# A change to a kernel

A Trainium2 kernel in raw Bass. Each change is traced through the code before it is run; then its result is given, and at the end why.

## The inputs

From the reference program:

~~~python
D_MODEL = 1024
BATCH = 1
SEQ = 1024
DEPTH = 2
GRID_W = 64
CTX_LEN = 256
Q_BLOCK = 128
ROPE_BASE = 10000.0
RMS_EPS = 1e-6
LN_EPS = 1e-5
MLA_HEADS = 8
MLA_Q_LORA = 384
MLA_KV_LORA = 256
MLA_NOPE = 64
MLA_ROPE = 32
MLA_V = 64
MLA_QK = MLA_NOPE + MLA_ROPE
MLA_SCALE = MLA_QK ** -0.5
HEAD_DIM = 64
GQA_HEADS = 8
GQA_KV_HEADS = 2
GQA_GROUP = GQA_HEADS // GQA_KV_HEADS
GQA_SCALE = HEAD_DIM ** -0.5
MIX_WIDTH = MLA_HEADS * MLA_V + GQA_HEADS * HEAD_DIM
IN_SPLITS = (MLA_Q_LORA,
             MLA_Q_LORA + MLA_KV_LORA,
             MLA_Q_LORA + MLA_KV_LORA + MLA_ROPE,
             MLA_Q_LORA + MLA_KV_LORA + MLA_ROPE + GQA_HEADS * HEAD_DIM,
             MLA_Q_LORA + MLA_KV_LORA + MLA_ROPE + (GQA_HEADS + GQA_KV_HEADS) * HEAD_DIM)
IN_COLS = MLA_Q_LORA + MLA_KV_LORA + MLA_ROPE + (GQA_HEADS + 2 * GQA_KV_HEADS) * HEAD_DIM
N_GROUPS = 4
EXPERTS_PER_GROUP = 8
N_EXPERTS = N_GROUPS * EXPERTS_PER_GROUP
TOP_K = 2
D_FF_EXPERT = 512
MOE_BLOCK = 128
def setup_inputs(seed: int = 0) -> dict:
    key = jax.random.key(seed)
    ks = jax.random.split(key, 26)
    f32 = jnp.float32
    L, D = DEPTH, D_MODEL
    def nrm(k, shape, scale):
        return jax.random.normal(k, shape, f32) * scale
    return {
        "x": nrm(ks[0], (BATCH, SEQ, D), 1.0),
        "c": nrm(ks[1], (BATCH, D), 1.0),
        "ctx": nrm(ks[2], (BATCH, CTX_LEN, D), 1.0),
        "c_ctx": nrm(ks[3], (D,), 1.0),
        "w_ada": nrm(ks[4], (L, D, 6 * D), D ** -0.5),
        "b_ada": nrm(ks[5], (L, 6 * D), 0.02),
        "w_in": nrm(ks[6], (L, D, IN_COLS), D ** -0.5),
        "g_q_a": 1.0 + nrm(ks[7], (L, MLA_Q_LORA), 0.02),
        "w_q_b": nrm(ks[8], (L, MLA_Q_LORA, MLA_HEADS * MLA_QK), MLA_Q_LORA ** -0.5),
        "g_kv_a": 1.0 + nrm(ks[9], (L, MLA_KV_LORA), 0.02),
        "w_kv_b": nrm(ks[10], (L, MLA_KV_LORA, MLA_HEADS * (MLA_NOPE + MLA_V)), MLA_KV_LORA ** -0.5),
        "g_gqa_q": 1.0 + nrm(ks[11], (L, HEAD_DIM), 0.02),
        "g_gqa_k": 1.0 + nrm(ks[12], (L, HEAD_DIM), 0.02),
        "w_o": nrm(ks[13], (L, MIX_WIDTH, D), MIX_WIDTH ** -0.5 * BETA),
        "ln1_g": 1.0 + nrm(ks[14], (L, D), 0.02),
        "ln1_b": nrm(ks[15], (L, D), 0.02),
        "w_router_grp": nrm(ks[16], (L, D, N_GROUPS), D ** -0.5),
        "b_router_grp": nrm(ks[17], (L, N_GROUPS), 0.01),
        "w_router_exp": nrm(ks[18], (L, D, N_EXPERTS), D ** -0.5),
        "b_router_exp": nrm(ks[19], (L, N_EXPERTS), 0.01),
        "w_gate": nrm(ks[20], (L, N_EXPERTS, D, D_FF_EXPERT), D ** -0.5),
        "w_up": nrm(ks[21], (L, N_EXPERTS, D, D_FF_EXPERT), D ** -0.5),
        "w_down": nrm(ks[22], (L, N_EXPERTS, D_FF_EXPERT, D), D_FF_EXPERT ** -0.5 * BETA),
        "ln2_g": 1.0 + nrm(ks[23], (L, D), 0.02),
        "ln2_b": nrm(ks[24], (L, D), 0.02),
    }
def setup_inputs(seed=0):
    import zlib
    import numpy as np
    out = dict(_drawn_inputs(seed))
    spreads = {}
    factors = {'ctx': 4.284,
     'g_q_a': 8.0,
     'g_kv_a': 8.0,
     'g_gqa_q': 8.0,
     'g_gqa_k': 8.0,
     'b_router_grp': 8.0,
     'b_router_exp': 6.266}
    for name, (base, spread) in spreads.items():
        noise = np.random.default_rng([zlib.crc32(name.encode()), seed]).standard_normal(out[name].shape)
        drawn = base * np.exp(spread * noise) if base else spread * noise
        out[name] = __import__('jax').numpy.asarray(drawn.astype(out[name].dtype))
    for name, factor in factors.items():
        out[name] = (out[name] * factor).astype(out[name].dtype)
    return out
~~~

## The kernel

This version passes the check below. Parts that the changes do not touch are left out, as marked.

~~~python
import numpy as np
import concourse.bass as bass
from concourse import mybir
from contextlib import ExitStack, contextmanager
F32 = mybir.dt.float32
I32 = mybir.dt.int32
F32R = mybir.dt.float32r
ALU = mybir.AluOpType
ACT = mybir.ActivationFunctionType
AX = mybir.AxisListType
P = 128
D = 1024
SEQ = 1024
CTX = 256
DEPTH = 2
KC = D // P
CT = CTX // P
LT = SEQ // P
NT = CT + LT
# ... lines 20 to 24 left out
QK = NOPE + ROPE
MLA_SCALE = QK ** -0.5
H_GQA, H_KV, HD = 8, 2, 64
# ... lines 28 to 34 left out
NGRP, PER, NE, TOPK, FF = 4, 8, 32, 2, 512
ALPHA = (2.0 * DEPTH) ** 0.25
# ... lines 37 to 39 left out
AD_N, AD_Q, AD_K, AD_BUF = 1024, 256, 2, 4
# ... lines 41 to 45 left out
        self.eng, self.sem, self.base, self.n = eng, sem, 0, 0
    def start(self, base):
        self.base, self.n = base, 0
# ... lines 49 to 52 left out
    def link(self, ins):
        self.eng.wait_ge(self.sem, self.step(ins) + 1)
@contextmanager
def semaphores(nc):
# ... lines 57 to 60 left out
            nc.sync.sem_inc(got[-1], start)
        return got[-1]
# ... lines 63 to 69 stand in the diff
    with ExitStack() as cx:
        new_semaphore = cx.enter_context(semaphores(nc))
        def sb(name, shape, dt=F32):
            return cx.enter_context(nc.sbuf_tensor(f"{name}{layer}", shape, dt))
        def sem(name, start=1):
            return new_semaphore(f"{name}{layer}", start)
# ... lines 76 to 82 left out
        xt = sb("xt", [P, D])
# ... lines 84 to 110 left out
        if first_layer:
# ... lines 112 to 115 left out
            adp = cx.enter_context(nc.psum_tensor(f"adp{layer}", [P, 512], F32))
            ad_full = [sem(f"ad_w_full{q}_", 0) for q in range(AD_BUF)]
# ... lines 118 to 123 stand in the diff
        z_full, z_out = sem("z_full"), sem("z_out")
        z_act, norm_in, norm_out, qa_ready = sem("z_act"), sem("norm_in"), sem("norm_out"), sem("qa_ready")
# ... lines 126 to 131 left out
        TG = 12
        NST = 7
        NPREP = 64 if first_layer else 128
        def ad_piece(step, q):
            at = step * AD_N
# ... lines 137 to 139 left out
        def _(sp):
# ... lines 141 to 161 left out
            if first_layer:
                sp.wait_ge(ad_out, AD_STEPS + 1)
                ada = S["ada"].rearrange("s (i j n) -> s i j n", j=4, n=AD_Q)
                for j in range(4):
                    sp.dma_start(ada[:, :, j, :], ad_row[32 * j:32 * j + 2, :, :]).then_inc(ad_stored, 16)
                sp.wait_ge(ad_stored, 65)
# ... lines 168 to 173 stand in the diff
                nc.gpsimd.memset(ad_silu[:, :, :], 0.0).then_inc(ad_clear, 1)
                nc.gpsimd.memset(ad_row[:, :, :], 0.0).then_inc(row_clear, 1)
                pool.wait_ge(row_clear, 2)
                bias = A["b_ada"].rearrange("l n -> (l n)").rearrange("(i j n) -> j i n", j=4, n=AD_Q)
                for j in range(4):
                    pool.dma_start(ad_row[32 * j:32 * j + 2, :, :], bias[j].partition_broadcast(2)).then_inc(ad_bias, 16)
# ... lines 180 to 182 left out
            with nc.allow_non_contiguous_dma(reason="a few thousand column entries"):
                if not first_layer:
                    for s in range(2):
                        for n, part in enumerate((0, 1)):
                            o = layer * 6 * D + part * D
                            pool.dma_start(mod[:, s, n, :], S["ada"][s, o:o + D].rearrange("(a p) -> p a", p=P)).then_inc(prep, 16)
                pool.dma_start(g_col[:, 0:3], A["g_q_a"][layer].rearrange("(a p) -> p a", p=P)).then_inc(prep, 16)
                pool.dma_start(g_col[:, 3:5], A["g_kv_a"][layer].rearrange("(a p) -> p a", p=P)).then_inc(prep, 16)
            pool.dma_start(r_a[:, 0, :], A["g_gqa_q"][layer].partition_broadcast(P)).then_inc(prep, 16)
            pool.dma_start(r_a[:, 1, :], A["g_gqa_k"][layer].partition_broadcast(P)).then_inc(prep, 16)
            def norm(t):
                pool.wait_ge(norm_in, t + 2)
                pool.wait_ge(act_step, 2 * t + 3)
                nc.gpsimd.tensor_tensor(ms[:, :], ms[:, :], C["eps"][:, 0:2 + G_ALL], ALU.add).then_inc(eps_added, 1)
# ... lines 197 to 204 stand in the diff
                        pool.wait_ge(ad_used, AD_BUF * (step - 1) + q + 2)
# ... lines 206 to 208 left out
                rows = S["xb"].rearrange("(b p) n -> p b n", p=P)
# ... lines 210 to 220 left out
        def _(act):
            def part_a1(t, g):
                act.wait_ge(t_full, g + 2)
                act.wait_ge(z_full, 3 * t + 1)
                for k in range(4):
                    ins = nc.scalar.activation(hT[:, k, :], tp[0][:, k, :], ACT.Identity,
                                               bias=modt[:, bass.ds(t, 1), 0, k:k + 1].rearrange("p a b -> p (a b)"),
                                               scale=modt[:, bass.ds(t, 1), 1, k:k + 1].rearrange("p a b -> p (a b)"))
                ins.then_inc(freed[0], 1)
            def load_x(t):
                if first_layer:
                    src = A["ctx"][0] if isinstance(t, int) and t < CT else A["x"][0]
                    at = t if isinstance(t, int) and t < CT else t - CT
                else:
# ... lines 235 to 240 stand in the diff
                act.wait_ge(z_act, t + 2)
                act.wait_ge(z_out, 2 * t + 2)
                nc.scalar.activation(junk[:, 0:QLORA], z[:, 0:QLORA], ACT.Square, scale=QLORA ** -0.5,
                                     accum_out=ms[:, 0:1]).then_inc(act_step, 1)
                act.wait_ge(act_step, 2 * t + 2)
                nc.scalar.activation(junk[:, 0:KVLORA], z[:, QLORA:Z_KR], ACT.Square, scale=KVLORA ** -0.5,
                                     accum_out=ms[:, 1:2]).then_inc(act_step, 1)
                act.wait_ge(norm_out, t + 2)
                nc.scalar.activation(qa[:, 0:3, :].rearrange("p a n -> p (a n)"), z[:, 0:QLORA], ACT.Copy,
                                     scale=rstd[:, 0:1])
                nc.scalar.activation(qa[:, 3:5, :].rearrange("p a n -> p (a n)"), z[:, QLORA:Z_KR], ACT.Copy,
                                     scale=rstd[:, 1:2]).then_inc(qa_ready, 1)
            def part_b1(t, g):
                act.wait_ge(t_full, g + 4)
                act.wait_ge(up_full, 4 * t + 1)
                nc.scalar.activation(qaT[:, 0:3, :], tp[0][:, 0:3, :], ACT.Copy).then_inc(freed[0], 1)
                for n in range(2):
                    act.wait_ge(up_full, 4 * t + n + 2)
                    nc.scalar.activation(q_tok[:, 4 * n:4 * n + 4, :], up[:, n, 0:4 * QK].rearrange("p (h d) -> p h d", h=4),
                                         ACT.Copy, scale=MLA_SCALE).then_inc(up_act, 1)
                act.wait_ge(up_full, 4 * t + 4)
                kv = up[:, 0, :].rearrange("p (h d) -> p h d", h=4)
                nc.scalar.activation(k_tok[:, 0:4, 0:NOPE], kv[:, :, 0:NOPE], ACT.Copy)
                act.wait_ge(q_stored, 16 * NST * t + 1)
                nc.scalar.activation(v[:, 0:4 * VD].rearrange("p (h d) -> p h d", h=4),
                                     kv[:, :, NOPE:NOPE + VD], ACT.Copy).then_inc(up_act, 1)
                act.wait_ge(dve_step, PRE + A2 + 6 + t * (A2 + B1) + 1)
                nc.scalar.activation(gq2[:, :, 0, :], g_tok[:, 0:H_GQA, :], ACT.Copy)
                nc.scalar.activation(gk2[:, 0, :, :, :], g_tok[:, H_GQA:G_ALL, :].unsqueeze(2).to_broadcast([P, H_KV, 2, HD]),
                                     ACT.Copy).then_inc(g_hi, 1)
            def part_b2(t, g):
                act.wait_ge(q_stored, 16 * NST * t + 1)
                for n, dst in enumerate((kT, kT, qT, qT)):
                    act.wait_ge(t_full, g + 5 + n + 1)
                    h0 = 4 * (n % 2)
                    nc.scalar.activation(dst[0][:, h0:h0 + 4, :], tp[n % 2][0:QK, :, :], ACT.Copy).then_inc(hi_done, 1)
                act.wait_ge(t_full, g + 10)
                nc.scalar.activation(gqT[:, 0:4, :], tp[0][:, :, :], ACT.Copy).then_inc(freed[0], 1)
                act.wait_ge(t_full, g + 12)
                nc.scalar.activation(gkT[:, 0:2, :], tp[0][:, 0:2, :], ACT.Copy).then_inc(freed[0], 1)
            if first_layer:
# ... lines 282 to 288 stand in the diff
                nc.scalar.activation(ad_silu[:, :, 0:2].rearrange("p a s -> p s a"), ad_c[:, :, :], ACT.Silu).then_inc(silu_done, 1)
                act.wait_ge(mod_taken, 2)
            else:
# ... lines 292 to 313 stand in the diff
        @block.vector
        def _(dve):
            ch = Chain(dve, dve_step)
            def turn(dst, src, heads, half, table, tile):
                w = 4 * half
                cos = table[:, bass.ds(tile, 1), 0, :].to_broadcast([P, heads, w])
                sin = table[:, bass.ds(tile, 1), 1, :].to_broadcast([P, heads, w])
# ... lines 321 to 329 left out
            def part_a1(t, g):
                dve.wait_ge(t_full, g + 3)
                dve.wait_ge(z_full, 3 * t + 1)
                for k in range(4, KC):
                    ins = nc.vector.tensor_scalar(hT[:, k, :], tp[1][:, k - 4, :],
                                                  modt[:, bass.ds(t, 1), 1, k:k + 1].rearrange("p a b -> p (a b)"),
# ... lines 336 to 346 stand in the diff
                dve.wait_ge(up_full, 4 * t + 5)
                kv = up[:, 1, :].rearrange("p (h d) -> p h d", h=4)
                nc.vector.tensor_copy(k_tok[:, 4:8, 0:NOPE], kv[:, :, 0:NOPE])
                dve.wait_ge(q_stored, 16 * NST * t + 1)
                nc.vector.tensor_copy(v[:, 4 * VD:8 * VD].rearrange("p (h d) -> p h d", h=4),
                                      kv[:, :, NOPE:NOPE + VD]).then_inc(up_dve, 1)
                ch.step(nc.vector.tensor_copy(v[:, 8 * VD:10 * VD], vg[:, :]))
                dve.wait_ge(g_hi, t + 2)
                ch.step(nc.vector.tensor_tensor(gq2[:, :, 1, :], g_tok[:, 0:H_GQA, :], gq2[:, :, 0, :].bitcast(F32), ALU.subtract))
                ch.step(nc.vector.tensor_tensor(gk2[:, 1, :, :, :], g_tok[:, H_GQA:G_ALL, :].unsqueeze(2).to_broadcast([P, H_KV, 2, HD]),
# ... lines 357 to 363 stand in the diff
                dve.wait_ge(z_out, 2 * t + 3)
                zg = z[:, Z_G:Z_V].rearrange("p (h d) -> p h d", d=HD)
                ch.link(nc.vector.scalar_tensor_tensor(sq[:, :, :], zg, 1.0 / HD, zg, ALU.mult, ALU.mult))
# ... lines 367 to 372 stand in the diff
                ch.link(nc.vector.tensor_tensor(gn[:, :, :], gn[:, :, :], g_row[:, :, :], ALU.mult))
            def part_b2(t, g):
                dve.wait_ge(q_stored, 16 * NST * t + 1)
                for n, dst in enumerate((kT, kT, qT, qT)):
# ... lines 377 to 380 left out
                dve.wait_ge(t_full, g + 11)
# ... lines 382 to 387 stand in the diff
                dve.wait_ge(ad_used, AD_BUF * (step + 1) + 1)
                row = ad_row[:, bass.ds(step, 1), :].rearrange("p a n -> p (a n)")
                nc.vector.tensor_tensor(row, adp[:, 0:AD_Q], row, ALU.add).then_inc(ad_out, 1)
            if first_layer:
# ... lines 392 to 402 left out
            ch.step(nc.vector.tensor_scalar(modt[:, :, 1, :], modt[:, :, 1, :], 1.0, None, ALU.add))
# ... lines 404 to 409 stand in the diff
                ch.step(nc.vector.tensor_scalar(w_q[:, k, :], w_q[:, k, :], g_col[:, k:k + 1], None, ALU.mult))
            for k in range(2):
                ch.step(nc.vector.tensor_scalar(w_kv[:, k, :], w_kv[:, k, :], g_col[:, 3 + k:4 + k], None, ALU.mult))
# ... lines 413 to 428 stand in the diff
            part_b2(NT - 1, 2 + TG * (NT - 1) - 2)
        @block.tensor
        def _(pe):
            ident = C["ident"]
# ... lines 433 to 439 stand in the diff
                        ins = nc.tensor.transpose(tp[b][:, k, :], xt[:, bass.ts(4 * b + k, P)], ident[:, :])
                    ins.then_inc(t_full, 1)
            def groups(jobs, taken, between=None):
                for n, job in enumerate(jobs):
# ... lines 444 to 464 left out
            def part_b1(t, taken):
                pe.wait_ge(qa_ready, t + 2)
                groups([[(qa[:, k, :], P) for k in range(3)], [(qa[:, k, :], P) for k in (3, 4)]], taken)
# ... lines 468 to 535 left out
def attention(nc, S, C, layer):
    G0 = H_MLA // 2
    first_layer = layer < DEPTH - 1
# ... lines 539 to 546 left out
    PT, QR, RC = 8, 5, P
# ... lines 548 to 586 left out
    with ExitStack() as cx:
        new_semaphore = cx.enter_context(semaphores(nc))
        def sb(n, shape, dt=F32):
            return cx.enter_context(nc.sbuf_tensor(f"at_{n}{layer}", shape, dt))
        def sem(n):
            return new_semaphore(f"at_{n}{layer}", 0)
# ... lines 593 to 608 left out
        k_loaded, g_loaded, v_loaded = [sem(f"k_loaded{s}") for s in range(2)], sem("g_loaded"), sem("v_loaded")
# ... lines 610 to 828 left out
        def _(dve):
# ... lines 830 to 846 left out
            def invert(u, pieces):
                for i in pieces:
# ... lines 849 to 852 left out
                    part = slice(i * RC, (i + 1) * RC)
# ... lines 854 to 878 left out
def norm_steps(nc, dve, ch, u, stats, mv, rs_wait, gain, bias, out, filler):
    for n in range(2):
        ch.step(nc.vector.bn_stats(stats[:, n, :], u[:, n * 512:(n + 1) * 512]))
    dve.wait_ge(ch.sem, ch.base + ch.n + 1)
    nc.vector.memset(filler, 0.0)
    rstd = rs_wait(nc.vector.bn_aggr(mv[:, :], stats[:, :, :]))
    ch.link(nc.vector.tensor_scalar(u[:, :], u[:, :], mv[:, 0:1], rstd, ALU.subtract, ALU.mult))
    ch.link(nc.vector.tensor_tensor(u[:, :], u[:, :], gain, ALU.mult))
    return nc.vector.tensor_tensor(out, u[:, :], bias, ALU.add)
def pool_rstd(nc, pool, C, mv, veps, rstd, mv_ready, eps_done, rstd_ready, t):
    pool.wait_ge(mv_ready, t + 2)
# ... lines 890 to 900 stand in the diff
            return cx.enter_context(nc.sbuf_tensor(f"mr_{n}_{name}", shape, F32))
        def sem(n, start=1):
            return new_semaphore(f"mr_{n}_{name}", start)
# ... lines 904 to 910 stand in the diff
        u = sb("u", [P, D])
        x1 = sb("x1", [P, D])
        h = sb("h", [P, D])
        hT = sb("hT", [P, KC, P])
        stats = sb("stats", [P, 2, 6])
        mv = sb("mv", [P, 2])
        veps = sb("veps", [P, 1])
        rstd = sb("rstd", [P, 1])
        filler = sb("filler", [P, 1])
# ... lines 920 to 922 left out
        w_loaded, v_loaded, o_loaded, x_loaded = sem("w_loaded"), sem("v_loaded", 0), sem("o_loaded"), sem("x_loaded")
        t_full, t_act, t_dve = sem("t_full"), sem("t_act"), sem("t_dve")
        o_taken = sem("o_taken")
        mix_full, r_full, steps = sem("mix_full"), sem("r_full"), sem("steps")
        mv_ready, eps_done, rstd_ready = sem("mv_ready"), sem("eps_done"), sem("rstd_ready")
# ... lines 928 to 933 stand in the diff
        def _(sp):
            def load(t):
                sp.dma_start(ot[:, :, :], S["o_s"][bass.ds(t + first, 1)].rearrange("a p c n -> p (a c) n")).then_inc(o_loaded, 16)
            load(0)
            sp.dma_start(w_o[:, :, :], A["w_o"][layer].rearrange("(a p) n -> p a n", p=P)).then_inc(w_loaded, 16)
            with sp.Fori(1, n_tiles) as t:
                sp.wait_ge(o_taken, t + 1)
# ... lines 941 to 951 stand in the diff
            pool.dma_start(b_r[:, NGRP:NR], A["b_router_exp"][layer].partition_broadcast(P)).then_inc(v_loaded, 16)
            with pool.Fori(0, n_tiles) as t:
                pool_rstd(nc, pool, C, mv, veps, rstd, mv_ready, eps_done, rstd_ready, t)
        @block.scalar
        def _(act):
            def take_o(t):
                act.wait_ge(o_loaded, 16 * (t + 1) + 1)
                act.wait_ge(mix_full, 2 * t + 1)
                nc.scalar.activation(oT[:, :, :], ot[:, :, :], ACT.Copy).then_inc(o_taken, 1)
            def take_h(t):
                act.wait_ge(t_full, 2 * t + 2)
# ... lines 963 to 969 stand in the diff
            def store(t):
                act.wait_ge(x1_ready, t + 2)
# ... lines 972 to 985 stand in the diff
        @block.tensor
        def _(pe):
            def groups(src, t_taken):
                for b in range(2):
                    pe.wait_ge(t_act if b == 0 else t_dve, t_taken + 1)
                    for k in range(4):
                        ins = nc.tensor.transpose(tp[b][:, k, :], src[:, bass.ts(4 * b + k, P)], C["ident"][:, :])
                    ins.then_inc(t_full, 1)
# ... lines 994 to 1000 stand in the diff
                                               start=(k == 0), stop=(k == KC - 1))
                    ins.then_inc(mix_full, 1)
            def route(t, taken):
                pe.wait_ge(h_ready, t + 2)
# ... lines 1005 to 1007 left out
                for k in range(KC):
# ... lines 1009 to 1016 stand in the diff
                route(t - 1, t - 1)
            route(n_tiles - 1, n_tiles - 1)
        @block.vector
        def _(dve):
            ch = Chain(dve, steps)
# ... lines 1022 to 1033 stand in the diff
                def rs(ins):
                    ins.then_inc(mv_ready, 1)
                    dve.wait_ge(mv_ready, t + 2)
# ... lines 1037 to 1061 stand in the diff
    nt = NT - t0
    nb = n_blocks(nt)
    MAXB = nt
    with ExitStack() as cx:
        new_semaphore = cx.enter_context(semaphores(nc))
        def sb(n, shape, dt=F32):
            return cx.enter_context(nc.sbuf_tensor(f"rt_{n}{layer}", shape, dt))
        def sem(n, start=1):
            return new_semaphore(f"rt_{n}{layer}", start)
# ... lines 1071 to 1100 left out
        LG = R["lg"][:, t0:NT, :]
# ... lines 1102 to 1123 left out
        def _(dve):
# ... lines 1125 to 1134 left out
            lg = LG[:, :, 0:NGRP]
# ... lines 1136 to 1159 left out
            ch.link(V.tensor_tensor(R["wt"][:, 0, 0:nt], m[:, :], pstar[:, :], ALU.mult))
            ch.link(V.tensor_tensor(R["wt"][:, 1, 0:nt], R["wt"][:, 0, 0:nt], e2[:, :], ALU.mult))
# ... lines 1162 to 1177 left out
                V.tensor_copy(R["idx"][:, k, 0:nt], dest[:, :]).then_inc(idx_ready, 1)
# ... lines 1179 to 1194 left out
def experts(nc, A, S, C, R, layer):
# ... lines 1196 to 1200 left out
    with ExitStack() as cx:
        new_semaphore = cx.enter_context(semaphores(nc))
        def sb(n, shape, dt=F32):
            return cx.enter_context(nc.sbuf_tensor(f"ex_{n}{layer}", shape, dt))
        def sem(n, start=1):
            return new_semaphore(f"ex_{n}{layer}", start)
# ... lines 1207 to 1210 left out
        xb = sb("xb", [P, 2, D])
# ... lines 1212 to 1224 left out
        x_loaded = [sem(f"x_loaded{u}", 0) for u in range(2)]
# ... lines 1226 to 1388 left out
def combine(nc, A, S, C, R, layer, out):
# ... lines 1390 to 1392 left out
    with ExitStack() as cx:
        new_semaphore = cx.enter_context(semaphores(nc))
        def sb(n, shape):
            return cx.enter_context(nc.sbuf_tensor(f"cb_{n}{layer}", shape, F32))
        def sem(n, start=1):
            return new_semaphore(f"cb_{n}{layer}", start)
        y = [sb(f"y{k}", [P, nt, D]) for k in range(TOPK)]
        bc = sb("bc", [P, 4, D])
        xt = sb("xt", [P, D])
        u = sb("u", [P, D])
        x2 = sb("x2", [P, D])
        stats = sb("stats", [P, 2, 6])
        mv = sb("mv", [P, 2])
        veps = sb("veps", [P, 1])
        rstd = sb("rstd", [P, 1])
        filler = sb("filler", [P, 1])
        gathered, w_loaded, x_loaded = [sem(f"gathered{t}", 0) for t in range(nt)], sem("w_loaded"), sem("x_loaded")
        steps, mv_ready, eps_done, rstd_ready = sem("steps"), sem("mv_ready"), sem("eps_done"), sem("rstd_ready")
        x_used, x2_ready, out_stored = sem("x_used"), sem("x2_ready"), sem("out_stored")
        block = cx.enter_context(nc.Block())
        STEPS = 7
        @block.gpsimd
        def _(pool):
            for t in range(nt):
                for k in range(TOPK):
                    pool.indirect_dma_start(y[k][:, t, :], None, S["xb"][:, :],
                                            bass.IndirectOffsetOnAxis(R["idx"][:, k, t:t + 1], 0),
                                            bounds_check=S["xb"].shape[0] - 1).then_inc(gathered[t], 16)
# ... lines 1421 to 1423 left out
        def _(sp):
            c0 = layer * 6 * D + 5 * D
# ... lines 1426 to 1438 left out
        def _(dve):
            ch = Chain(dve, steps)
            dve.wait_ge(w_loaded, 65)
            for gate, first, n in ((0, 0, CT), (1, CT, LT)):
# ... lines 1443 to 1445 left out
                for i in range(n):
# ... lines 1447 to 1458 left out
                    def rs(ins):
# ... lines 1460 to 1467 left out
def backbone(nc, A, consts, out, stop=None):
    S = {}
    def dram(name, shape):
        S[name] = nc.dram_tensor(name, shape, F32, kind="Internal").ap()
# ... lines 1472 to 1481 left out
    with ExitStack() as cx:
        C = {k: cx.enter_context(nc.sbuf_tensor(f"c_{k}", list(consts[k].shape), F32)) for k in CONSTS}
        C["dram"] = consts
        C["xb_zeroed"] = cx.enter_context(nc.semaphore("xb_zeroed"))
        R = {"lg": cx.enter_context(nc.sbuf_tensor("logits", [P, NT, NGRP + NE], F32)),
             "wt": cx.enter_context(nc.sbuf_tensor("weights", [P, TOPK, NT], F32)),
             "idx": cx.enter_context(nc.sbuf_tensor("slots", [P, TOPK, NT], I32)),
             "blk": cx.enter_context(nc.sbuf_tensor("blocks", [P, NB + 3], I32))}
        loaded = cx.enter_context(nc.semaphore("consts_loaded"))
        with nc.Block() as block:
            @block.sync
            def _(sp):
                for k in CONSTS:
                    n = len(consts[k].shape)
                    at = (slice(None),) * n
                    sp.dma_start(C[k][at], consts[k]).then_inc(loaded, 16)
                sp.wait_ge(loaded, 16 * len(CONSTS))
# ... lines 1499 to 1522 stand in the diff
        "w_gate", "w_up", "w_down", "ln2_g", "ln2_b"]
# ... lines 1524 to 1552 left out
def kernel(**inputs):
# ... lines 1554 to 1556 left out
    arrays, A, consts = {}, {}, {}
    for name in _INS:
        a = np.ascontiguousarray(inputs[name])
        arrays[f"in_{name}"] = a
        A[name] = nc.dram_tensor(f"in_{name}", a.shape, mybir.dt.from_np(a.dtype), kind="ExternalInput").ap()
    for name, a in constants().items():
        arrays[f"const_{name}"] = a
        consts[name] = nc.dram_tensor(f"const_{name}", a.shape, F32, kind="ExternalInput").ap()
# ... lines 1565 to 1568 left out
~~~

## The check

Each version is built for the chip and then run in the instruction-level simulator with its race detector on. The run must end, and the outputs must be finite and agree with the reference within bounds. A version can fail by a data race, a semaphore race, a deadlock, NaN or inf, wrong values, a read of memory that it has not written, or a refusal by the build. The simulator fills memory that was never written with NaN and refuses most reads of bytes that still belong to an earlier tile.

## Change 1, to the kernel above

~~~diff
--- before.py
+++ after.py
@@ -63,7 +63,7 @@
     yield new
     nc.clear_and_free_semaphores(got)
     nc.all_engine_barrier()
-def projections(nc, A, S, C, layer):
+def projections(nc, A, S, C, R, layer):
     last_layer = layer == DEPTH - 1
     first_layer = layer == 0
     ZW = Z_ALL // 3
@@ -118,6 +118,23 @@
             ad_used, ad_out = sem("ad_used"), sem("ad_out")
             ad_small, ad_bias, ad_clear, row_clear, silu_done = sem("ad_small"), sem("ad_bias", 0), sem("ad_clear"), sem("row_clear"), sem("silu_done")
             mod_turned, mod_taken, ad_stored = sem("mod_turned"), sem("mod_taken"), sem("ad_stored")
+        else:
+            cy = sb("cy", [P, TOPK, D])
+            cbc = sb("cbc", [P, 4, D])
+            cx_in = sb("cx_in", [P, D])
+            cv = sb("cv", [P, D])
+            cu = sb("cu", [P, D])
+            cn = sb("cn", [P, D])
+            cstats = sb("cstats", [P, 2, 6])
+            cmv = sb("cmv", [P, 2])
+            cveps = sb("cveps", [P, 1])
+            crstd = sb("crstd", [P, 1])
+            cshift = sb("cshift", [P, 1])
+            cfill = sb("cfill", [P, 1])
+            y_loaded, rows_loaded, old_x = sem("y_loaded", 0), sem("rows_loaded", 0), sem("old_x", 0)
+            y_first, y_used, c_step, mv_ready = sem("y_first"), sem("y_used"), sem("c_step"), sem("mv_ready")
+            c_rstd, c_normed, c_gained, x_ready, x_stored = sem("c_rstd"), sem("c_normed"), sem("c_gained"), sem("x_ready"), sem("x_stored")
+            c_veps, c_scaled, c_used = sem("c_veps"), sem("c_scaled"), sem("c_used")
         w_loaded, x_loaded = sem("w_loaded"), sem("x_loaded")
         prep = sem("prep", 0)
         t_full, freed, hi_done = sem("t_full"), [sem("freed0"), sem("freed1")], sem("hi_done")
@@ -168,6 +185,28 @@
             sp.wait_ge(q_stored, 16 * NST * NT + 1)
         @block.gpsimd
         def _(pool):
+            def gather(t):
+                for k in range(TOPK):
+                    pool.indirect_dma_start(cy[:, k, :], None, S["xb"][:, :],
+                                            bass.IndirectOffsetOnAxis(R["idx"][:, k, t:t + 1], 0),
+                                            bounds_check=S["xb"].shape[0] - 1).then_inc(y_loaded, 16)
+            def spread(t):
+                pool.wait_ge(mv_ready, t + 2)
+                nc.gpsimd.tensor_tensor(cveps[:, :], cmv[:, 1:2], C["eps"][:, 15:16], ALU.add).then_inc(c_veps, 1)
+                pool.wait_ge(c_veps, t + 2)
+                nc.gpsimd.tensor_tensor(crstd[:, :], cveps[:, :], C["mhalf"][:, 0:1], ALU.pow).then_inc(c_scaled, 1)
+                pool.wait_ge(c_scaled, t + 2)
+                nc.gpsimd.tensor_tensor(cshift[:, :], cmv[:, 0:1], crstd[:, :], ALU.mult).then_inc(c_rstd, 1)
+            def finish(t):
+                pool.wait_ge(c_normed, t + 2)
+                nc.gpsimd.tensor_tensor(cn[:, :], cn[:, :], cbc[:, 2, :], ALU.mult).then_inc(c_gained, 1)
+                pool.wait_ge(c_gained, t + 2)
+                if t > 0:
+                    pool.wait_ge(t_full, 3 if t == 1 else 2 + TG * (t - 2) + 3)
+                    pool.wait_ge(x_stored, 16 * t + 1)
+                nc.gpsimd.tensor_tensor(xt[:, :], cn[:, :], cbc[:, 3, :], ALU.add).then_inc(x_ready, 1)
+            if not first_layer:
+                gather(0)
             if first_layer:
                 for q in range(AD_BUF):
                     pool.dma_start(ad_w[:, q], ad_piece(0, q)).then_inc(ad_full[q], 16)
@@ -197,8 +236,25 @@
                 pool.wait_ge(eps_added, t + 2)
                 nc.gpsimd.tensor_tensor(rstd[:, :], ms[:, :], C["mhalf"][:, 0:2 + G_ALL], ALU.pow).then_inc(norm_out, 1)
             if not first_layer:
-                with pool.Fori(0, NT) as t:
-                    norm(t)
+                pool.wait_ge(rows_loaded, 64)
+                for t in range(2):
+                    pool.wait_ge(y_used, t + 2)
+                    gather(t + 1)
+                    spread(t)
+                    finish(t)
+                pool.wait_ge(y_used, 4)
+                gather(3)
+                spread(2)
+                for t in range(1, NT):
+                    norm(t - 1)
+                    if t + 1 < NT:
+                        finish(t + 1)
+                    if t + 2 < NT:
+                        pool.wait_ge(y_used, t + 4)
+                        if t + 3 < NT:
+                            gather(t + 3)
+                        spread(t + 2)
+                norm(NT - 1)
             else:
                 def ad_load(step):
                     for q in range(AD_BUF):
@@ -235,6 +291,23 @@
                     src, at = S["x_s"], t
                 act.dma_start(xt[:, :], src.rearrange("(t p) n -> t p n", p=P)[bass.ds(at, 1)]
                               .rearrange("a p n -> p (a n)")).then_inc(x_loaded, 16)
+            def load_old(t):
+                act.wait_ge(c_used, t + 1)
+                act.dma_start(cx_in[:, :], S["x_s"].rearrange("(t p) n -> t p n", p=P)[bass.ds(t, 1)]
+                              .rearrange("a p n -> p (a n)")).then_inc(old_x, 16)
+            def first_y(t):
+                act.wait_ge(y_loaded, 16 * TOPK * (t + 1))
+                act.wait_ge(y_used, t + 1)
+                nc.scalar.activation(cv[:, :], cy[:, 0, :], ACT.Copy,
+                                     scale=R["wt"][:, 0, bass.ds(t, 1)]).then_inc(y_first, 1)
+            def normed(t):
+                act.wait_ge(c_rstd, t + 2)
+                act.wait_ge(x_ready, t + 1)
+                nc.scalar.activation(cn[:, :], cu[:, :], ACT.Identity, bias=cshift[:, 0:1], scale=crstd[:, 0:1]).then_inc(c_normed, 1)
+            def store_x(t):
+                act.wait_ge(x_ready, t + 2)
+                act.dma_start(S["x_s"].rearrange("(t p) n -> t p n", p=P)[bass.ds(t, 1)]
+                              .rearrange("a p n -> p (a n)"), xt[:, :]).then_inc(x_stored, 16)
             def part_a2(t):
                 act.wait_ge(z_full, 3 * t + 2)
                 nc.scalar.activation(z[:, 0:ZW], zp[:, 0, 0:ZW], ACT.Copy).then_inc(z_act, 1)
@@ -282,7 +355,15 @@
                 with nc.allow_non_contiguous_dma(reason="two vectors in columns"):
                     act.dma_start(ad_c[:, 0, :], A["c_ctx"].rearrange("(p a) -> p a", a=KC)).then_inc(ad_small, 16)
                     act.dma_start(ad_c[:, 1, :], A["c"][0].rearrange("(p a) -> p a", a=KC)).then_inc(ad_small, 16)
-            load_x(0)
+            if first_layer:
+                load_x(0)
+            else:
+                load_old(0)
+                o = (layer - 1) * 6 * D + 5 * D
+                act.dma_start(cbc[:, 0, :], S["ada"][0, o:o + D].partition_broadcast(P)).then_inc(rows_loaded, 16)
+                act.dma_start(cbc[:, 1, :], S["ada"][1, o:o + D].partition_broadcast(P)).then_inc(rows_loaded, 16)
+                act.dma_start(cbc[:, 2, :], A["ln2_g"][layer - 1].partition_broadcast(P)).then_inc(rows_loaded, 16)
+                act.dma_start(cbc[:, 3, :], A["ln2_b"][layer - 1].partition_broadcast(P)).then_inc(rows_loaded, 16)
             if first_layer:
                 act.wait_ge(ad_small, 33)
                 act.wait_ge(ad_clear, 2)
@@ -292,22 +373,49 @@
                 act.wait_ge(prep, NPREP)
             nc.scalar.activation(modt[:, 0:CT], mod[:, 0:1].to_broadcast([P, CT, 2, KC]), ACT.Copy)
             nc.scalar.activation(modt[:, CT:NT], mod[:, 1:2].to_broadcast([P, LT, 2, KC]), ACT.Copy).then_inc(modt_ready, 1)
+            if not first_layer:
+                first_y(0)
+                load_old(1)
+                normed(0)
+                store_x(0)
             act.wait_ge(dve_step, PRE + 1)
             part_a1(0, 0)
-            act.wait_ge(t_full, 3)
-            load_x(1)
-            def tile(t):
+            if first_layer:
+                act.wait_ge(t_full, 3)
+                load_x(1)
+            else:
+                for t in (1, 2):
+                    first_y(t)
+                    load_old(t + 1)
+                    normed(t)
+            def tile(t, ahead=True, load=True):
                 g = 2 + TG * (t - 1)
                 part_a1(t, g)
-                if not isinstance(t, int):
-                    act.wait_ge(t_full, g + 3)
-                    load_x(t + 1)
+                if first_layer:
+                    if load:
+                        act.wait_ge(t_full, g + 3)
+                        load_x(t + 1)
+                else:
+                    store_x(t)
+                    if ahead:
+                        first_y(t + 2)
                 part_a2(t - 1)
                 part_b1(t - 1, g)
+                if not first_layer and load:
+                    load_old(t + 3)
                 part_b2(t - 1, g)
-            with act.Fori(1, NT - 1) as t:
-                tile(t)
-            tile(NT - 1)
+                if not first_layer and ahead:
+                    normed(t + 2)
+            if first_layer:
+                with act.Fori(1, NT - 1) as t:
+                    tile(t)
+                tile(NT - 1, load=False)
+            else:
+                with act.Fori(1, NT - 3) as t:
+                    tile(t)
+                tile(NT - 3, load=False)
+                tile(NT - 2, ahead=False, load=False)
+                tile(NT - 1, ahead=False, load=False)
             part_a2(NT - 1)
             part_b1(NT - 1, 2 + TG * (NT - 1) - 2)
             part_b2(NT - 1, 2 + TG * (NT - 1) - 2)
@@ -336,11 +444,13 @@
                                                   modt[:, bass.ds(t, 1), 0, k:k + 1].rearrange("p a b -> p (a b)"),
                                                   ALU.mult, ALU.add)
                 ins.then_inc(freed[1], 1)
-            def part_b1(t, g):
+            def part_b1(t, g, later=None):
                 dve.wait_ge(t_full, g + 5)
                 dve.wait_ge(up_full, 4 * t + 1)
                 nc.vector.tensor_copy(qaT[:, 3:5, :], tp[1][:, 0:2, :]).then_inc(freed[1], 1)
                 turn(g_tok[:, :, :], gn[:, :, :], G_ALL, HD // 4, rope_gqa, t)
+                if later is not None:
+                    gated(later)
                 dve.wait_ge(up_act, 3 * t + 3)
                 r = q_tok[:, :, NOPE:QK]
                 turn(r, r, H_MLA + 1, ROPE // 4, rope_mla, t)
@@ -357,7 +467,9 @@
                                                 gk2[:, 0, :, :, :].bitcast(F32), ALU.subtract))
                 ch.link(nc.vector.tensor_copy(k_tok[:, :, NOPE:QK],
                                               q_tok[:, H_MLA:H_MLA + 1, NOPE:QK].to_broadcast([P, H_MLA, ROPE])))
-            def part_a2(t):
+                if later is not None:
+                    spread_of(later)
+            def part_a2(t, later=None):
                 for n in (1, 2):
                     dve.wait_ge(z_full, 3 * t + n + 2)
                     nc.vector.tensor_copy(z[:, n * ZW:(n + 1) * ZW], zp[:, n, 0:ZW]).then_inc(z_out, 1)
@@ -367,6 +479,8 @@
                 nc.vector.tensor_reduce(ms[:, 2:2 + G_ALL], sq[:, :, :], AX.X, ALU.add).then_inc(norm_in, 1)
                 ch.step(nc.vector.tensor_copy(vg[:, :], z[:, Z_V:Z_ALL]))
                 ch.step(nc.vector.tensor_copy(q_tok[:, H_MLA, NOPE:QK], z[:, Z_KR:Z_G]))
+                if later is not None:
+                    weigh(later)
                 dve.wait_ge(norm_out, t + 2)
                 ch.link(nc.vector.tensor_tensor(gn[:, :, :], zg,
                                                 rstd[:, 2:2 + G_ALL].unsqueeze(2).to_broadcast([P, G_ALL, HD]), ALU.mult))
@@ -382,6 +496,24 @@
                 nc.vector.tensor_copy(gqT[:, 4:8, :], tp[1][:, :, :]).then_inc(freed[1], 1)
                 dve.wait_ge(t_full, g + 13)
                 nc.vector.tensor_copy(gkT[:, 2:4, :], tp[1][:, 0:2, :]).then_inc(freed[1], 1)
+            def weigh(t):
+                dve.wait_ge(y_first, t + 2)
+                dve.wait_ge(c_normed, t + 1)
+                nc.vector.scalar_tensor_tensor(cu[:, :], cy[:, 1, :], R["wt"][:, 1, bass.ds(t, 1)], cv[:, :], ALU.mult, ALU.add).then_inc(y_used, 1)
+            def gated(t):
+                dve.wait_ge(y_used, t + 2)
+                gate = 0 if isinstance(t, int) and t < CT else 1
+                nc.vector.tensor_tensor(cu[:, :], cu[:, :], cbc[:, gate, :], ALU.mult).then_inc(c_step, 1)
+            def spread_of(t):
+                dve.wait_ge(c_step, 3 * t + 2)
+                dve.wait_ge(old_x, 16 * (t + 1))
+                nc.vector.scalar_tensor_tensor(cu[:, :], cx_in[:, :], ALPHA, cu[:, :], ALU.mult, ALU.add).then_inc(c_used, 1)
+                dve.wait_ge(c_used, t + 2)
+                for n in range(2):
+                    nc.vector.bn_stats(cstats[:, n, :], cu[:, n * 512:(n + 1) * 512]).then_inc(c_step, 1)
+                dve.wait_ge(c_step, 3 * t + 4)
+                nc.vector.memset(cfill[:, :], 0.0)
+                nc.vector.bn_aggr(cmv[:, :], cstats[:, :, :]).then_inc(mv_ready, 1)
             def ad_take(step):
                 if not first_layer:
                     return
@@ -404,6 +536,11 @@
             ch.step(nc.vector.tensor_scalar(g_row[:, 0:H_GQA, :], r_a[:, 0:1, :].to_broadcast([P, H_GQA, HD]),
                                             GQA_SCALE, None, ALU.mult))
             ch.step(nc.vector.tensor_copy(g_row[:, H_GQA:G_ALL, :], r_a[:, 1:2, :].to_broadcast([P, H_KV, HD])))
+            if not first_layer:
+                dve.wait_ge(rows_loaded, 64)
+                weigh(0)
+                gated(0)
+                spread_of(0)
             dve.wait_ge(w_loaded, 49)
             dve.wait_ge(t_loaded, 33)
             for k in range(3):
@@ -413,16 +550,29 @@
             assert ch.n == PRE
             part_a1(0, 0)
             ad_take(2)
-            with dve.Fori(1, NT) as t:
+            if not first_layer:
+                for t in (1, 2):
+                    weigh(t)
+                    gated(t)
+                    spread_of(t)
+            def tile(t, ahead):
                 g = 2 + TG * (t - 1)
                 ch.start((t - 1) * (A2 + B1) + PRE)
                 part_a1(t, g)
-                part_a2(t - 1)
+                part_a2(t - 1, t + 2 if ahead else None)
                 assert ch.n == A2
                 ad_take(t + 2)
-                part_b1(t - 1, g)
+                part_b1(t - 1, g, t + 2 if ahead else None)
                 assert ch.n == A2 + B1
                 part_b2(t - 1, g)
+            if first_layer:
+                with dve.Fori(1, NT) as t:
+                    tile(t, False)
+            else:
+                with dve.Fori(1, NT - 2) as t:
+                    tile(t, True)
+                tile(NT - 2, False)
+                tile(NT - 1, False)
             ch.start(PRE + (NT - 1) * (A2 + B1))
             part_a2(NT - 1)
             part_b1(NT - 1, 2 + TG * (NT - 1) - 2)
@@ -433,7 +583,10 @@
             def bank_free(b, n):
                 pe.wait_ge(freed[b], n + 1)
             def part_x(t, taken):
-                pe.wait_ge(x_loaded, 16 * (t + 1) + 1)
+                if first_layer:
+                    pe.wait_ge(x_loaded, 16 * (t + 1) + 1)
+                else:
+                    pe.wait_ge(x_ready, t + 2)
                 for b in range(2):
                     bank_free(b, taken)
                     for k in range(4):
@@ -890,11 +1043,13 @@
     nc.gpsimd.tensor_tensor(veps[:, :], mv[:, 1:2], C["eps"][:, 15:16], ALU.add).then_inc(eps_done, 1)
     pool.wait_ge(eps_done, t + 2)
     nc.gpsimd.tensor_tensor(rstd[:, :], veps[:, :], C["mhalf"][:, 0:1], ALU.pow).then_inc(rstd_ready, 1)
-def mix_and_route(nc, A, S, C, LG, layer, stream):
-    first, end = (0, CT) if stream == 0 else (CT, NT)
-    n_tiles = end - first
+def mix_and_route(nc, A, S, C, LG, layer):
+    first = 0 if layer < DEPTH - 1 else CT
+    n_tiles = NT - first
+    n_ctx = CT - first
+    streams = (0, 1) if n_ctx else (1,)
     NR = NGRP + NE
-    name = f"{'ctx' if stream == 0 else 'lat'}{layer}"
+    name = f"{layer}"
     with ExitStack() as cx:
         new_semaphore = cx.enter_context(semaphores(nc))
         def sb(n, shape):
@@ -904,7 +1059,8 @@
         w_o = sb("w_o", [P, KC, D])
         w_r = sb("w_r", [P, KC, NR])
         b_r = sb("b_r", [P, NR])
-        bc = sb("bc", [P, 5, D])
+        bc = sb("bc", [P, 2, 3, D])
+        ln = sb("ln", [P, 2, D])
         ot = sb("ot", [P, KC, P])
         xt = sb("xt", [P, D])
         oT = sb("oT", [P, KC, P])
@@ -928,6 +1084,7 @@
         x1_ready, h_ready, out_stored = sem("x1_ready"), sem("h_ready"), sem("out_stored")
         block = cx.enter_context(nc.Block())
         STEPS = 9
+        V_LOADS = 3 * len(streams) + 6
         def row(ap, t):
             return ap.rearrange("(t p) n -> t p n", p=P)[bass.ds(t + first, 1)].rearrange("a p n -> p (a n)")
         @block.sync
@@ -941,11 +1098,12 @@
                 load(t)
         @block.gpsimd
         def _(pool):
-            for n, part in enumerate((2, 3, 4)):
-                c0 = layer * 6 * D + part * D
-                pool.dma_start(bc[:, n, :], S["ada"][stream, c0:c0 + D].partition_broadcast(P)).then_inc(v_loaded, 16)
-            pool.dma_start(bc[:, 3, :], A["ln1_g"][layer].partition_broadcast(P)).then_inc(v_loaded, 16)
-            pool.dma_start(bc[:, 4, :], A["ln1_b"][layer].partition_broadcast(P)).then_inc(v_loaded, 16)
+            for stream in streams:
+                for n, part in enumerate((2, 3, 4)):
+                    c0 = layer * 6 * D + part * D
+                    pool.dma_start(bc[:, stream, n, :], S["ada"][stream, c0:c0 + D].partition_broadcast(P)).then_inc(v_loaded, 16)
+            pool.dma_start(ln[:, 0, :], A["ln1_g"][layer].partition_broadcast(P)).then_inc(v_loaded, 16)
+            pool.dma_start(ln[:, 1, :], A["ln1_b"][layer].partition_broadcast(P)).then_inc(v_loaded, 16)
             pool.dma_start(w_r[:, :, 0:NGRP], A["w_router_grp"][layer].rearrange("(a p) n -> p a n", p=P)).then_inc(v_loaded, 16)
             pool.dma_start(w_r[:, :, NGRP:NR], A["w_router_exp"][layer].rearrange("(a p) n -> p a n", p=P)).then_inc(v_loaded, 16)
             pool.dma_start(b_r[:, 0:NGRP], A["b_router_grp"][layer].partition_broadcast(P)).then_inc(v_loaded, 16)
@@ -963,7 +1121,8 @@
                 nc.scalar.activation(hT[:, 0:4, :], tp[0][:, :, :], ACT.Copy).then_inc(t_act, 1)
             def load_x(t):
                 if layer == 0:
-                    src = A["ctx" if stream == 0 else "x"][0].rearrange("(t p) n -> t p n", p=P)[bass.ds(t, 1)].rearrange("a p n -> p (a n)")
+                    own, at = (A["ctx"], t) if isinstance(t, int) and t < n_ctx else (A["x"], t - n_ctx)
+                    src = own[0].rearrange("(t p) n -> t p n", p=P)[bass.ds(at, 1)].rearrange("a p n -> p (a n)")
                 else:
                     src = row(S["x_s"], t)
                 act.dma_start(xt[:, :], src).then_inc(x_loaded, 16)
@@ -972,14 +1131,18 @@
                 act.dma_start(row(S["x_s"], t), x1[:, :]).then_inc(out_stored, 16)
                 act.wait_ge(h_ready, t + 2)
                 act.dma_start(row(S["h_s"], t), h[:, :]).then_inc(out_stored, 16)
-            load_x(0)
-            take_o(0)
-            with act.Fori(1, n_tiles) as t:
+            def tile(t):
                 take_o(t)
                 act.wait_ge(x1_ready, t + 1)
                 load_x(t)
                 store(t - 1)
                 take_h(t - 1)
+            load_x(0)
+            take_o(0)
+            for t in range(1, n_ctx):
+                tile(t)
+            with act.Fori(max(n_ctx, 1), n_tiles) as t:
+                tile(t)
             store(n_tiles - 1)
             take_h(n_tiles - 1)
             act.wait_ge(out_stored, 32 * n_tiles + 1)
@@ -994,7 +1157,7 @@
             def mix(t):
                 pe.wait_ge(o_taken, t + 2)
                 if not (isinstance(t, int) and t == 0):
-                    pe.wait_ge(steps, STEPS * (t - 1) + 4)
+                    pe.wait_ge(steps, STEPS * (t - 1) + 3 + len(streams))
                 for n in range(2):
                     for k in range(KC):
                         ins = nc.tensor.matmul(mp[:, n * 512:(n + 1) * 512], oT[:, k, :], w_o[:, k, n * 512:(n + 1) * 512],
@@ -1009,8 +1172,8 @@
                     ins = nc.tensor.matmul(rp[:, 0:NR], hT[:, k, :], w_r[:, k, :], start=(k == 0), stop=(k == KC - 1))
                 ins.then_inc(r_full, 1)
             pe.wait_ge(w_loaded, 17)
-            pe.wait_ge(v_loaded, 144)
-            pe.wait_ge(steps, 2)
+            pe.wait_ge(v_loaded, 16 * V_LOADS)
+            pe.wait_ge(steps, 1 + len(streams))
             mix(0)
             with pe.Fori(1, n_tiles) as t:
                 mix(t)
@@ -1022,12 +1185,12 @@
             def take_h(t):
                 dve.wait_ge(t_full, 2 * t + 3)
                 nc.vector.tensor_copy(hT[:, 4:8, :], tp[1][:, :, :]).then_inc(t_dve, 1)
-            def norm(t):
-                ch.start(1 + STEPS * t)
+            def norm(t, stream):
+                ch.start(len(streams) + STEPS * t)
                 for n in range(2):
                     dve.wait_ge(mix_full, 2 * t + n + 2)
                     ch.step(nc.vector.tensor_tensor(u[:, n * 512:(n + 1) * 512], mp[:, n * 512:(n + 1) * 512],
-                                                    bc[:, 0, n * 512:(n + 1) * 512], ALU.mult))
+                                                    bc[:, stream, 0, n * 512:(n + 1) * 512], ALU.mult))
                 dve.wait_ge(steps, ch.base + ch.n + 1)
                 dve.wait_ge(x_loaded, 16 * (t + 1) + 1)
                 ch.link(nc.vector.scalar_tensor_tensor(u[:, :], xt[:, :], ALPHA, u[:, :], ALU.mult, ALU.add))
@@ -1037,25 +1200,30 @@
                     dve.wait_ge(rstd_ready, t + 2)
                     dve.wait_ge(out_stored, 32 * t + 1)
                     return rstd[:, 0:1]
-                norm_steps(nc, dve, ch, u, stats, mv, rs, bc[:, 3, :], bc[:, 4, :], x1[:, :], filler[:, :]).then_inc(x1_ready, 1)
+                norm_steps(nc, dve, ch, u, stats, mv, rs, ln[:, 0, :], ln[:, 1, :], x1[:, :], filler[:, :]).then_inc(x1_ready, 1)
                 dve.wait_ge(x1_ready, t + 2)
-                ch.link(nc.vector.tensor_tensor(h[:, :], x1[:, :], bc[:, 2, :], ALU.mult))
+                ch.link(nc.vector.tensor_tensor(h[:, :], x1[:, :], bc[:, stream, 2, :], ALU.mult))
                 assert ch.n == STEPS - 1
-                nc.vector.tensor_tensor(h[:, :], h[:, :], bc[:, 1, :], ALU.add).then_inc(h_ready, 1)
+                nc.vector.tensor_tensor(h[:, :], h[:, :], bc[:, stream, 1, :], ALU.add).then_inc(h_ready, 1)
             def logits(t):
                 dve.wait_ge(r_full, t + 2)
                 ch.step(nc.vector.tensor_tensor(LG[:, bass.ds(t + first, 1), :].rearrange("p a n -> p (a n)"), rp[:, 0:NR],
                                                 b_r[:, :], ALU.add))
-            dve.wait_ge(v_loaded, 144)
-            ch.link(nc.vector.tensor_scalar(bc[:, 2, :], bc[:, 2, :], 1.0, None, ALU.add))
-            norm(0)
-            with dve.Fori(1, n_tiles) as t:
+            def tile(t, stream):
                 take_h(t - 1)
-                ch.start(STEPS * t)
+                ch.start(STEPS * t + len(streams) - 1)
                 logits(t - 1)
-                norm(t)
+                norm(t, stream)
+            dve.wait_ge(v_loaded, 16 * V_LOADS)
+            for stream in streams:
+                ch.link(nc.vector.tensor_scalar(bc[:, stream, 2, :], bc[:, stream, 2, :], 1.0, None, ALU.add))
+            norm(0, streams[0])
+            for t in range(1, n_ctx):
+                tile(t, 0)
+            with dve.Fori(max(n_ctx, 1), n_tiles) as t:
+                tile(t, 1)
             take_h(n_tiles - 1)
-            ch.start(STEPS * n_tiles)
+            ch.start(STEPS * n_tiles + len(streams) - 1)
             logits(n_tiles - 1)
 def routing(nc, S, C, R, layer):
     t0 = 0 if layer < DEPTH - 1 else CT
@@ -1499,24 +1667,20 @@
         for layer in range(DEPTH):
             with nc.sbuf_tensor(f"zeros{layer}", [P, D if layer == 0 else 8], F32) as zeros:
                 C["zeros"] = zeros
-                projections(nc, A, S, C, layer)
+                projections(nc, A, S, C, R, layer)
             if stop == "proj":
                 return S
             attention(nc, S, C, layer)
             if stop == "attn":
                 return S
-            if layer < DEPTH - 1:
-                mix_and_route(nc, A, S, C, R["lg"], layer, 0)
-            mix_and_route(nc, A, S, C, R["lg"], layer, 1)
+            mix_and_route(nc, A, S, C, R["lg"], layer)
             if stop == "mix":
                 return S
             routing(nc, S, C, R, layer)
             if stop == "route":
                 return S
             experts(nc, A, S, C, R, layer)
-            combine(nc, A, S, C, R, layer, out)
-            if stop == "layer0":
-                return S
+        combine(nc, A, S, C, R, DEPTH - 1, out)
     return S
 _INS = ["x", "c", "ctx", "c_ctx", "w_ada", "b_ada", "w_in", "g_q_a", "w_q_b", "g_kv_a", "w_kv_b", "g_gqa_q", "g_gqa_k",
         "w_o", "ln1_g", "ln1_b", "w_router_grp", "b_router_grp", "w_router_exp", "b_router_exp",
~~~

### Trace

1. Hunks in order.
- `projections` gains `R`. Layer 1 gains cy, cbc, cx_in, cv, cu, cn, statistics tiles and their semaphores.
- Pool: `gather`, `spread`, `finish`, and a static `norm` schedule.
- ScalarE: `load_old`, `first_y`, `normed`, `store_x`, and a new tile order.
- VectorE: `weigh`, `gated`, `spread_of`, run two tiles ahead.
- TensorE: `part_x` waits on `x_ready`.
- `mix_and_route`: both streams in one call, with `bc [P,2,3,D]`, `ln`, and new step counts.
- `backbone`: combine remains only for the last layer.

2. Gather slots. `y_loaded` starts at 0, and each tile adds 32. `first_y(t)` waits for `16 * TOPK * (t + 1)`: 32, 64, ..., 320. Pool issues gather(t+1) only after `y_used >= t+2`. `weigh(t)` follows `y_first`, so both halves of cy have been read by then. Pool iterations 1 to 6 issue gathers 4 to 9. No gather shares a count with an unfinished earlier tile.

3. Is `cv` or `cu` overwritten early? `first_y(t)` waits `y_used >= t+1`, which means weigh(t-1) is complete. `weigh(t)` waits `c_normed >= t+1`, so `normed(t-1)` has read cu. `gated` waits `y_used >= t+2`. `c_step` becomes 3t+2 after gated and 3t+4 after both bn_stats, matching its waits. `c_used` reaches t+2 before bn_stats reads cu. These links close the VectorE chain.

4. Statistics. `bn_aggr(t)` follows weigh(t), hence normed(t-1), hence `c_rstd >= t+1`. Pool has therefore finished reading the old cmv. Pool's add, pow and multiply are linked by `c_veps` and `c_scaled`. The producing instruction carries each increment.

5. Arithmetic of the split normalisation. Pool writes `nc.gpsimd.tensor_tensor(cshift[:, :], cmv[:, 0:1], crstd[:, :], ALU.mult)`, so cshift = mean·rstd. ScalarE then runs `nc.scalar.activation(cn[:, :], cu[:, :], ACT.Identity, bias=cshift[:, 0:1], scale=crstd[:, 0:1])`. The Trainium skill, "ScalarE: Activation LUTs", gives func(scale·in + bias). The result is rstd·u + rstd·mean. `norm_steps` computes `ALU.subtract, ALU.mult`, which is rstd·u − rstd·mean. Does another line negate the shift? Its only writer is the multiply above. crstd is a pow result of variance plus eps and is positive. cmv is written only by `bn_aggr`. `finish` applies only `cbc[:, 2, :]` and `cbc[:, 3, :]`. The sign is wrong on every tile by 2·mean·rstd.

6. Does the size matter? cu is `ALPHA` times a layer-normalised row plus a gated expert sum. Its mean over 1024 columns is small but nonzero. If the gated part is a few tenths in spread, its mean is near 0.2/32. With rstd near 0.7, the added offset is near one percent. That offset enters layer 1's projections. `g_gqa_q` and `g_gqa_k` are both scaled by 8, so GQA scores have a spread near 8·8·64^0.5·64^-0.5 = 64. One percent on q and k moves scores by a good fraction of one unit, enough to change softmax weights visibly. Top-2 routing can then flip for tokens with close logits. LN1 mostly removes a constant residual offset, but it does not undo the changed attention.

7. Old rows. `load_old(t)` waits `c_used >= t+1`. The prologue loads rows 0 to 3, and loop trips 1 to 6 load 4 to 9. Row t is read before store_x(t): x_ready(t) depends on normed(t), and that depends on old_x. Gate rows: tiles 0 and 1 use gate 0. Tile 2 and register tiles use gate 1, matching `CT = 2`.

8. Deadlock question, first trips. Pool finish(0) needs normed(0), which needs spread(0), already issued. ScalarE stores tile 0 and runs `part_a1(0, 0)`. PE transposes tile 0 after `x_ready >= 2`. Pool finish(1) waits t_full 3 and x_stored 17. ScalarE normed(2) needs x_ready 3, supplied by finish(1). No cycle appears.

9. Middle trip t=4. ScalarE tile 4 stores row 4 and runs first_y(6). Gather 6 was issued in pool iteration 3. VectorE weigh(6) needs c_normed 7 from normed(5), at the end of ScalarE tile 3. ScalarE's load_old(7) waits for spread_of(6), which follows VectorE's part_b1(3). The `g_hi` it needs is already incremented in ScalarE part_b1. Pool finish(5) waits t_full 2+12·3+3 = 41, the transposes of tile 4, and x_stored 81. Every supplier precedes its consumer.

10. Last trips. ScalarE tile 7 runs first_y(9) and normed(9). Pool t=7 waits y_used 11 and spreads 9, and t=8 finishes 9. VectorE's loop ends at t=7 with later=9. Tiles 8 and 9 use none. The counts end together.

11. `x_stored` at the end. finish(9) waits 16·9+1 = 145, covering stores 0 to 8. store_x(9) raises it to 161, and no printed line waits for 161 before `nc.clear_and_free_semaphores(got)`. By the Trainium skill's "DMA: Bandwidth & Descriptors", only the full count shows landing; another queue's progress does not. Other stores are awaited, such as `q_stored` and `out_stored`. This is a real ordering gap on paper. Whether block exit covers outstanding DMAs is in no printed line. The transfer is issued well before the block ends, so it would land early in time.

12. Merged mix. For layer 0, len(streams)=2. Steps start at 1 and reach 3 after the two scale adds. PE's first wait, `1 + len(streams)`, is 3. After norm(t-1)'s two multiplies the value is 1+2+9(t-1)+2 = 9(t-1)+5, equal to `STEPS * (t - 1) + 3 + len(streams)`. Logits start at 9t+1, and steps have reached 9t+2, including the initial one. norm resumes at 9t+2. V_LOADS is 12, six rows plus two LN and four router loads. Layer 1 gives 9, the old 144. Context tiles are static, so `A["ctx"]` is chosen for t<2 and `A["x"]` with t−2 afterwards.

13. Operands. Pool touches SBUF only. R["idx"] and R["wt"] keep layer 0's values until the next routing. `zeros` is D wide only in layer 0, so no layer-1 refill of xb is indicated. The SBUF total cannot be formed from the printed lines.

14. Weighing. The added-mean sign in step 5 is certain on every schedule and reaches every layer-1 input row. Its result is finite. The unawaited last store would surface earlier if the detector counts it, but that rests on block-exit behaviour not shown. The forecast is finite outputs beyond the bounds, with a semaphore race as the main alternative.

Verdict before the run: it gives wrong values (chance of passing: 6 in 100).

### Result

The version failed with a semaphore race.

~~~text
SemaphoreRace: Pool (I-9312) clears semaphore 113:x_stored1 from 161 to 0 but is not ordered after these increments of it, which may then land after it:
  Activation (I-8439) (incremented it to 161)
~~~

## Trying a fix

Step 11 found it: `store_x(9)`, Activation I-8439, raises x_stored1 to 161, and no wait orders Pool I-9312's clear after it. ScalarE must end with `16 * NT + 1`. Step 5's sign fault, not yet reached by the check, is mended by negating the mean before `mv_ready`.

~~~diff
--- before.py
+++ after.py
@@ -136,4 +136,5 @@
             c_rstd, c_normed, c_gained, x_ready, x_stored = sem("c_rstd"), sem("c_normed"), sem("c_gained"), sem("x_ready"), sem("x_stored")
             c_veps, c_scaled, c_used = sem("c_veps"), sem("c_scaled"), sem("c_used")
+            c_aggr = sem("c_aggr")
         w_loaded, x_loaded = sem("w_loaded"), sem("x_loaded")
         prep = sem("prep", 0)
@@ -420,4 +421,6 @@
             part_b1(NT - 1, 2 + TG * (NT - 1) - 2)
             part_b2(NT - 1, 2 + TG * (NT - 1) - 2)
+            if not first_layer:
+                act.wait_ge(x_stored, 16 * NT + 1)
         @block.vector
         def _(dve):
@@ -514,5 +517,7 @@
                 dve.wait_ge(c_step, 3 * t + 4)
                 nc.vector.memset(cfill[:, :], 0.0)
-                nc.vector.bn_aggr(cmv[:, :], cstats[:, :, :]).then_inc(mv_ready, 1)
+                nc.vector.bn_aggr(cmv[:, :], cstats[:, :, :]).then_inc(c_aggr, 1)
+                dve.wait_ge(c_aggr, t + 2)
+                nc.vector.tensor_scalar(cmv[:, 0:1], cmv[:, 0:1], -1.0, None, ALU.mult).then_inc(mv_ready, 1)
             def ad_take(step):
                 if not first_layer:
~~~

Ten stores of 16 from a start of 1 give 161, so the final wait is satisfiable and orders the clear after every store. `c_aggr` rises once a tile and is awaited at t+2 before the negation; `mv_ready` keeps its count. The bias becomes −mean·rstd. One more semaphore is a small risk. The later stages, which this run had not reached, are the larger one, though their counts agree on paper. Chance of passing: 82 in 100.

The patched version passed the check.

The patched version passed, so the end wait and the negated mean work together in the simulator; it was not run on a chip, and neither hunk was tested alone. The wait cures the race, and the negation corrects the shift by the code. ScalarE now stays in its block until store 9 lands, and VectorE has one more wait and operation per tile before `mv_ready`. Negating in Pool's `spread` would also serve.

## Why change 1 failed

The rule, as the message puts it, is that a semaphore's clear must be ordered after every earlier increment of it. Pool's waits in `finish` protect the reuse of `xt`: each covers the stores before the tile it is about to write, so the last store has no successor to wait for it. Before the change layer 1's `projections` only loaded `xt` from `S["x_s"]`, and no store into `S["x_s"]` by way of `x_stored` existed to be drained.

By the Trainium skill's "DMA: Bandwidth & Descriptors", only the full count shows that data has landed, so on a chip nothing orders this store with the clear either. A late increment would dirty the semaphore. The store is issued well before ScalarE's remaining `part_a2`, `part_b1` and `part_b2` work, so it has likely landed; harm is possible but not run.

The second fault has its own rule: an activation adds its bias, so a subtraction of mean·rstd needs the negated product there.

The trace in hindsight. Steps 11 and 14 went wrong. Step 11 had the exact gap, then softened it with "it would land early in time" and a doubt about block exit. Early issue is not an order. The printed code drains other stores by explicit waits: `sp.wait_ge(q_stored, 16 * NST * NT + 1)`, `sp.wait_ge(ad_stored, 65)`, `act.wait_ge(out_stored, 32 * n_tiles + 1)`.

Step 14 ranked the sign fault first as "certain on every schedule". The missing wait is just as independent of schedule, and its clear comes at the end of layer 1's `projections`, before any output is compared.

The sign fault of step 5 is real by the code. Its size in step 6 is an estimate, and its effect alone was not run, so no run shows whether it would have exceeded the bounds. The recounted values in steps 7 to 10 and 12 hold.

To carry over. When a change adds a DMA whose semaphore is freed at the end of a block, compare the final count (here 161) with the largest value any engine waits for (here 145). Rank a missing final wait by where the clear runs, ahead of wrong values that only the output comparison would show.
